# A change to a kernel

A Trainium2 kernel in Tile. Each change is traced through the code before it is run; then its result is given, and at the end why.

## The inputs

From the reference program:

~~~python
D_MODEL = 1024
BATCH = 1
SEQ = 512
DEPTH = 2
DN_HEADS = 8
DN_HEAD_DIM = 128
DN_WIDTH = DN_HEADS * DN_HEAD_DIM
DN_CONV = 4
DN_CHUNK = 64
DA_HEADS = 12
DA_HEAD_DIM = 64
DA_WIDTH = DA_HEADS * DA_HEAD_DIM
DA_PATTERNS = ((128, 1), (512, 4), (2048, 16))
DA_BLOCK = 128
ALIBI_MAX_EXP = 8.0
D_FF = 2816
MACARON_WEIGHT = 0.5
NORM_EPS = 1e-6
N_ADA = 9
IN_SPLITS = (3 * DN_WIDTH, DN_WIDTH, DN_HEADS, DN_HEADS,
             DA_WIDTH, DA_WIDTH, DA_WIDTH, D_MODEL, D_MODEL)
IN_COLS = 3 * DN_WIDTH + DN_WIDTH + 2 * DN_HEADS + 3 * DA_WIDTH + 2 * D_MODEL
kernel_name = "hybrid_deltanet_dilated_attn_macaron_adaln"
_drawn_inputs = setup_inputs
def setup_inputs(seed: int = 0) -> dict:
    key = jax.random.key(seed)
    ks = jax.random.split(key, 24)
    f32 = jnp.float32
    D = D_MODEL
    def nrm(k, shape, scale):
        return jax.random.normal(k, shape, f32) * scale
    x = nrm(ks[0], (BATCH, SEQ, D), 1.0)
    c = nrm(ks[1], (BATCH, D), 1.0)
    ada_w = nrm(ks[2], (DEPTH, D, N_ADA * D), 0.5 * D ** -0.5)
    ada_b = nrm(ks[3], (DEPTH, N_ADA * D), 0.02)
    ln_ffn1 = 1.0 + nrm(ks[4], (DEPTH, D), 0.02)
    ln_mix = 1.0 + nrm(ks[5], (DEPTH, D), 0.02)
    ln_ffn2 = 1.0 + nrm(ks[6], (DEPTH, D), 0.02)
    ffn1_wg = nrm(ks[7], (DEPTH, D, D_FF), D ** -0.5)
    ffn1_wu = nrm(ks[8], (DEPTH, D, D_FF), D ** -0.5)
    ffn1_wd = nrm(ks[9], (DEPTH, D_FF, D), D_FF ** -0.5)
    w_in = nrm(ks[10], (DEPTH, D, IN_COLS), D ** -0.5)
    conv_w = nrm(ks[11], (DEPTH, DN_CONV, 3 * DN_WIDTH), DN_CONV ** -0.5)
    a_log = jnp.log(jax.random.uniform(ks[12], (DEPTH, DN_HEADS), f32, 1.0, 16.0))
    dt = jnp.exp(jax.random.uniform(ks[13], (DEPTH, DN_HEADS), f32,
                                    math.log(1e-3), math.log(1e-1)))
    dt_bias = dt + jnp.log(-jnp.expm1(-dt))
    dn_norm = 1.0 + nrm(ks[14], (DEPTH, DN_HEAD_DIM), 0.02)
    w_a = nrm(ks[15], (DEPTH, DN_WIDTH, D), DN_WIDTH ** -0.5)
    w_b = nrm(ks[16], (DEPTH, DA_WIDTH, D), DA_WIDTH ** -0.5)
    w_o = nrm(ks[17], (DEPTH, D, D), D ** -0.5)
    ffn2_wg = nrm(ks[18], (DEPTH, D, D_FF), D ** -0.5)
    ffn2_wu = nrm(ks[19], (DEPTH, D, D_FF), D ** -0.5)
    ffn2_wd = nrm(ks[20], (DEPTH, D_FF, D), D_FF ** -0.5)
    final_norm = 1.0 + nrm(ks[21], (D,), 0.02)
    return {"x": x, "c": c, "ada_w": ada_w, "ada_b": ada_b,
            "ln_ffn1": ln_ffn1, "ln_mix": ln_mix, "ln_ffn2": ln_ffn2,
            "ffn1_wg": ffn1_wg, "ffn1_wu": ffn1_wu, "ffn1_wd": ffn1_wd,
            "w_in": w_in, "conv_w": conv_w, "a_log": a_log, "dt_bias": dt_bias,
            "dn_norm": dn_norm, "w_a": w_a, "w_b": w_b, "w_o": w_o,
            "ffn2_wg": ffn2_wg, "ffn2_wu": ffn2_wu, "ffn2_wd": ffn2_wd,
            "final_norm": final_norm}
def setup_inputs(seed=0):
    import zlib
    import numpy as np
    out = dict(_drawn_inputs(seed))
    spreads = {}
    factors = {'ln_ffn1': 8.0, 'ln_mix': 8.0, 'ln_ffn2': 8.0, 'dn_norm': 8.0, 'final_norm': 2.75}
    for name, (base, spread) in spreads.items():
        noise = np.random.default_rng([zlib.crc32(name.encode()), seed]).standard_normal(out[name].shape)
        drawn = base * np.exp(spread * noise) if base else spread * noise
        out[name] = __import__('jax').numpy.asarray(drawn.astype(out[name].dtype))
    for name, factor in factors.items():
        out[name] = (out[name] * factor).astype(out[name].dtype)
    return out
~~~

## The kernel

This version passes the check below. Parts that the changes do not touch are left out, as marked.

~~~python
import math
from contextlib import ExitStack
import concourse.bass as bass
import concourse.tile as tile
from concourse import mybir
from concourse._compat import with_exitstack
F32 = mybir.dt.float32
F32R = mybir.dt.float32r
I32 = mybir.dt.int32
AF = mybir.ActivationFunctionType
OP = mybir.AluOpType
AX = mybir.AxisListType
PSUM = bass.MemoryType.PSUM
DRAM = bass.MemoryType.DRAM
L = 2
D = 1024
S = 512
NF = 8
FF = 22
NT = 4
DH = 8
EPS = 1e-6
SUMS, SPREAD = 24, 50
NBIG = 75
CHUNKS = ((0, 8), (8, 16), (16, 22))
T_BA = 32
T_DA = 33
T_GA = 51
T_GB = 59
MIX = ([("head", i) for i in range(4)] + [("pair", 0), ("pair", 1), ("head", 4), ("pair", 2), ("head", 5),
                                          ("pair", 3), ("head", 6), ("pair", 4), ("head", 7), ("pair", 5)])
def ffn_order():
    seq = []
    gu = list(range(FF))
    nxt = 0
    for ci, (lo, hi) in enumerate(CHUNKS):
        ahead = min(hi + 1, FF)
        while nxt < ahead:
            seq.append(("gu", gu[nxt]))
            nxt += 1
        seq.append(("down", ci))
    return seq
@with_exitstack
def trunk(ctx: ExitStack, tc: tile.TileContext, x, c, ada_w, ada_b, ln, w_gu, w_dn, w_in, conv_w,
# ... lines 45 to 47 left out
    const = ctx.enter_context(tc.tile_pool(name="const", bufs=1))
    wp = ctx.enter_context(tc.tile_pool(name="wp", bufs=1))
    bigp = ctx.enter_context(tc.tile_pool(name="bigp", bufs=NBIG))
    dnp = ctx.enter_context(tc.tile_pool(name="dnp", bufs=1))
    sp = ctx.enter_context(tc.tile_pool(name="sp", bufs=2))
    psp = ctx.enter_context(tc.tile_pool(name="psp", bufs=8, space=PSUM))
    drp = ctx.enter_context(tc.tile_pool(name="drp", bufs=2, space=DRAM))
    uid = [0]
    def nm(s):
        uid[0] += 1
        return f"{s}_{uid[0]}"
    def big(s, shape=(128, 512), dt=F32):
        return bigp.tile(list(shape), dt, name=nm(s), tag="big")
    def bank(s, shape=(128, 512)):
        return psp.tile(list(shape), F32, name=nm(s), tag="ps")
    def small(s, shape, dt=F32, bufs=2):
        return sp.tile(list(shape), dt, name=nm(s), tag=s, bufs=bufs)
    V, A, P, T = nc.vector, nc.scalar, nc.gpsimd, nc.tensor
    cm = const.tile([128, 4, 128], F32, name="cm")
    triu, after, ident, onesm = (cm[:, i, :] for i in range(4))
    caT = [big("ca") for i in range(2)]
    h = [big("h") for k in range(NF)]
    lnt = const.tile([128, 3 * L, NF], F32, name="lnt")
    fin = const.tile([128, NF], F32, name="fin")
    adab = const.tile([128, L, 72], F32, name="adab")
    mod = const.tile([128, L, 72], F32, name="mod")
    acc2 = const.tile([128, L, 72, 2], F32, name="acc2")
    cw = const.tile([128, L, 24, 4], F32, name="cw")
    dnn = const.tile([128, L], F32, name="dnn")
    alog = const.tile([128, L, DH], F32, name="alog")
    dtb = const.tile([128, L, DH], F32, name="dtb")
# ... lines 79 to 89 left out
    def step(lane):
        q = lanes[lane]
        i = 0
        while i < len(q):
            if q[i][1] > 1:
                q[i][1] -= 1
            else:
                try:
                    q[i][1] = next(q[i][0]) or 1
                except StopIteration:
                    q.pop(i)
# ... lines 101 to 104 left out
    def run(lane, gen):
        lanes[lane].append([gen, 1])
    def tick():
        for n in lanes:
            step(n)
        ada_tick()
    def drain(*names):
        while any(lanes[n] for n in names):
            for n in lanes:
                step(n)
    units = []
    for l in range(L):
        for f in range(2):
            if f == 1:
                units.append((("in", l, T_BA), w_in[l, T_BA], 8))
                for kind, i in MIX:
                    for j in ((8, 0, 16) if kind == "head" else (T_DA, T_DA + 6, T_DA + 12)):
                        units.append((("in", l, j + i), w_in[l, j + i], 8))
                for o in range(8):
# ... lines 124 to 134 left out
            for kind, i in ffn_order():
                if kind == "gu":
                    for gu in range(2):
                        units.append((("gu", l, f, i, gu), w_gu[l, f, i, gu], 8))
                else:
                    lo, hi = CHUNKS[i]
                    for o in range(8):
                        units.append((("dn", l, f, i, o),
                                      w_dn[l, f, o][:, lo * 128:hi * 128], hi - lo))
    NRAW = 4
    st = {"load": 0, "split": 0, "use": 0, "ahead": 3}
    raws, splits = {}, {}
    def w_load():
        n = st["load"]
        if n >= len(units):
            return
        key, src, nk = units[n]
        r = wp.tile([128, nk, 128], F32, name=nm("wr"), tag="wr", bufs=NRAW)
        nc.sync.dma_start(out=r, in_=src.rearrange("p (k c) -> p k c", c=128))
        raws[n] = r
        st["load"] += 1
    def w_split():
        n = st["split"]
        while st["load"] <= n:
            w_load()
# ... lines 160 to 162 left out
        for k0 in range(0, nk, 4):
            m = min(4, nk - k0)
            wh, wl = big("wh", (128, m, 128), F32R), big("wl", (128, m, 128), F32R)
            A.activation(out=wh, in_=r[:, k0:k0 + m], func=AF.Copy)
            V.tensor_tensor(out=wl, in0=r[:, k0:k0 + m], in1=wh.bitcast(F32), op=OP.subtract)
            parts.append((wh, wl))
        splits[n] = [(parts[k // 4][0][:, k % 4, :], parts[k // 4][1][:, k % 4, :]) for k in range(nk)]
        st["split"] += 1
        w_load()
    def w_get(key, ahead=None):
        n = st["use"]
        ahead = st["ahead"] if ahead is None else ahead
        assert units[n][0] == key, (units[n][0], key)
        while st["split"] <= min(n + ahead, len(units) - 1):
            w_split()
        st["use"] += 1
        return splits.pop(n)
    Q = 4
    def mm_list(lst):
        for i, (ps, lhsT, rhs, start, stop) in enumerate(lst):
            T.matmul(ps, lhsT=lhsT, rhs=rhs, start=start, stop=stop)
            if i % Q == Q - 1:
                tick()
    def passes(w, xs, ks, sl=slice(0, S)):
        return ([(w[k][0], xs[k][0][:, sl]) for k in ks] + [(w[k][1], xs[k][0][:, sl]) for k in ks]
                + [(w[k][0], xs[k][1][:, sl]) for k in ks])
    def dense(key, xs):
        w = w_get(key)
        ps = bank("mm")
        lst = passes(w, xs, range(len(xs)))
        mm_list([(ps, a, b, i == 0, i == len(lst) - 1) for i, (a, b) in enumerate(lst)])
        return ps
    def dense_late(keys, xs):
        ws = [w_get(k_) for k_ in keys]
        pss = [bank("mm") for _ in keys]
        n = len(xs) - 1
        for w, ps in zip(ws, pss):
            lst = passes(w, xs, range(n))
            mm_list([(ps, a, b, i == 0, False) for i, (a, b) in enumerate(lst)])
        for w, ps in zip(ws, pss):
            lst = passes(w, xs, [n])
            mm_list([(ps, a, b, False, i == 2) for i, (a, b) in enumerate(lst)])
        return pss
    ada_seq = []
    for l in range(L):
# ... lines 208 to 215 left out
        ada_seq += [(l, c_, i) for c_ in cols for i in range(2)]
    ada = {"pos": 0, "load": 0, "cnt": 0, "rate": 0.0, "stop": len(ada_seq)}
    ada_raw = {}
    NADA = 4
    def ada_load():
        n = ada["load"]
        if n < len(ada_seq):
            l, col, i = ada_seq[n]
            r = big("ad")
            nc.sync.dma_start(out=r, in_=ada_w[l, col][:, 512 * i:512 * i + 512])
            ada_raw[n] = r
            ada["load"] += 1
    def ada_step(split=False):
        n = ada["pos"]
        while ada["load"] < min(n + (NADA if ada["rate"] > 0 else 1), ada["stop"]):
            ada_load()
        l, col, i = ada_seq[n]
        r = ada_raw.pop(n)
        acc = acc2[:, l, col, i:i + 1]
        if split:
            P.tensor_tensor(out=r, in0=r, in1=caT[i], op=OP.mult)
            A.activation(out=r, in_=r, func=AF.Copy, scale=0.5, accum_out=acc)
        else:
            V.scalar_tensor_tensor(out=r, in0=r, scalar=0.5, in1=caT[i], op0=OP.mult, op1=OP.mult,
                                   accum_out=acc)
        ada["pos"] += 1
    def ada_tick():
        if ada["rate"] <= 0 or ada["pos"] >= ada["stop"]:
            return
        ada["cnt"] += ada["rate"]
        while ada["cnt"] >= 1 and ada["pos"] < ada["stop"]:
            ada["cnt"] -= 1
            ada_step()
    def ada_need(l, g):
        sl = slice(8 * g, 8 * g + 8)
        last = max(i for i, (l_, c_, _) in enumerate(ada_seq) if l_ == l and sl.start <= c_ < sl.stop)
        while ada["pos"] <= last:
            ada_step()
        m = mod[:, l, sl]
        V.tensor_tensor(out=m, in0=acc2[:, l, sl, 0], in1=acc2[:, l, sl, 1], op=OP.add)
        V.tensor_tensor(out=m, in0=m, in1=adab[:, l, sl], op=OP.add)
        return m
    def rsqrt_ops(E, v, n, s, iters=3):
        y = small(s + "y", [128, n])
        yi = small(s + "i", [128, n], I32)
        vh = small(s + "h", [128, n])
        a = small(s + "a", [128, n])
        E.tensor_scalar(out=yi, in0=v.bitcast(I32), scalar1=-0.5, scalar2=float(0x5F3759DF),
                        op0=OP.mult, op1=OP.add)
        yield y
        E.tensor_scalar(out=vh, in0=v, scalar1=-0.5, scalar2=None, op0=OP.mult)
        yield y
        cur = yi.bitcast(F32)
        for _ in range(iters):
            E.tensor_tensor(out=a, in0=cur, in1=cur, op=OP.mult)
            yield y
            E.tensor_tensor(out=a, in0=a, in1=vh, op=OP.mult)
            yield y
            if E is P:
                E.tensor_scalar(out=a, in0=a, scalar1=1.5, scalar2=None, op0=OP.add)
                yield y
                E.tensor_tensor(out=y, in0=a, in1=cur, op=OP.mult)
            else:
                E.scalar_tensor_tensor(out=y, in0=a, scalar=1.5, in1=cur, op0=OP.add, op1=OP.mult)
            yield y
            cur = y
    def rsqrt_small(E, v, n, s):
        for y in rsqrt_ops(E, v, n, s):
            pass
        return y
    nacc = {}
    HALF = [slice(0, 256), slice(256, 512)]
    def norm_sq(k, sl=slice(0, S)):
        if k == 0:
            nacc["t"] = big("acc")
        sq = nacc["t"] if k == 0 else big("sq")
        A.activation(out=sq[:, sl], in_=h[k][:, sl], func=AF.Square)
        def add():
            if k:
                V.tensor_tensor(out=nacc["t"][:, sl], in0=nacc["t"][:, sl], in1=sq[:, sl], op=OP.add)
        return add
    def norm_acc(k):
        norm_sq(k)()
    class Norm:
        def __init__(self, t0, n):
            self.t0, self.n, self.acc = t0, n, nacc["t"]
        def sums(self):
            self.ps = bank("ns")
            self.b = self.ps[:, :128 * self.n] if self.n < NT else bank("nb")
            c0 = 128 * self.n if self.n < NT else 0
            for i in range(self.n):
                t = self.t0 + i
                T.matmul(self.ps[:, c0 + i:c0 + i + 1], lhsT=self.acc[:, 128 * t:128 * t + 128],
                         rhs=onesm[:, 0:1], start=True, stop=True)
            self.src = self.ps[:, c0:c0 + self.n]
        def newton(self):
            v = small("nv", [128, self.n])
            V.tensor_scalar(out=v, in0=self.src, scalar1=1.0 / D, scalar2=EPS, op0=OP.mult, op1=OP.add)
            yield
            it = rsqrt_ops(V, v, self.n, "nr")
            for y in it:
                self.r = y
                yield
        def spread(self):
            for i in range(self.n):
                T.matmul(self.b[:, 128 * i:128 * i + 128], lhsT=self.r[:, i:i + 1].to_broadcast([128, 128]),
                         rhs=ident, start=True, stop=True)
    def gains(l, i):
        sh, sc = ada_need(l, 3 * i), ada_need(l, 3 * i + 1)
        G = small("G", [128, NF], bufs=4)
        V.scalar_tensor_tensor(out=G, in0=sc, scalar=1.0, in1=lnt[:, 3 * l + i, :], op0=OP.add, op1=OP.mult)
        return G, sh
    def u_ops(k, u, sl, b, G, sh):
        n = sl.stop - sl.start
        y1, y = big("y1"), big("y")
        V.tensor_tensor(out=y1[:, :n], in0=h[k][:, sl], in1=b, op=OP.mult)
        A.activation(out=u[0][:, sl], in_=y1[:, :n], func=AF.Identity, scale=G, bias=sh)
        P.tensor_scalar(out=y[:, :n], in0=y1[:, :n], scalar1=G, scalar2=sh, op0=OP.mult, op1=OP.add)
        def low():
            V.tensor_tensor(out=u[1][:, sl], in0=y[:, :n], in1=u[0][:, sl].bitcast(F32), op=OP.subtract)
        return low
    def pull(gen, n=1):
        for _ in range(n):
            next(gen, None)
    def tail(keys, xs, gt, nxt):
        o0 = NF - len(keys)
        ws = [w_get(k_, ahead=len(keys) - 1 - i) for i, k_ in enumerate(keys)]
        pss = [bank("tl") for _ in keys]
        nk = len(xs)
        nws = [w_get(k_, ahead=0) for k_ in nxt[2]] if nxt else []
        def mms(j, hf):
            lst = passes(ws[j], xs, range(nk), HALF[hf])
            return [(pss[j][:, HALF[hf]], a, b, i == 0, i == len(lst) - 1) for i, (a, b) in enumerate(lst)]
        def upd(j, hf):
            o, sl = o0 + j, HALF[hf]
            V.scalar_tensor_tensor(out=h[o][:, sl], in0=pss[j][:, sl], scalar=gt[:, o:o + 1], in1=h[o][:, sl],
                                   op0=OP.mult, op1=OP.add)
            return norm_sq(o, sl)
        G, sh = gains(*nxt[:2]) if nxt else (None, None)
        adds = []
        for j in range(len(keys)):
# ... lines 357 to 373 left out
        if nxt is None:
# ... lines 375 to 379 left out
            n1.spread()
            for hf, n_ in ((0, n0), (1, n1)):
                for k in range(NF):
                    y = big("fy")
                    V.tensor_tensor(out=y[:, :256], in0=h[k][:, HALF[hf]], in1=n_.b, op=OP.mult)
                    A.activation(out=y[:, :256], in_=y[:, :256], func=AF.Copy, scale=fin[:, k:k + 1])
                    nc.sync.dma_start(out=out[k][:, HALF[hf]], in_=y[:, :256])
            return None
        pn = [bank("mm") for _ in nws]
        us = [(big("uh", dt=F32R), big("ul", dt=F32R)) for _ in range(NF)]
        def first(k, hf):
            for w, p in zip(nws, pn):
                for part in range(2):
                    T.matmul(p[:, HALF[hf]], lhsT=w[k][part], rhs=us[k][0][:, HALF[hf]],
                             start=k == 0 and part == 0, stop=False)
        def late(hf):
            return [(p[:, HALF[hf]], w[k][0], us[k][1][:, HALF[hf]], False, k == NF - 1)
                    for w, p in zip(nws, pn) for k in range(NF)]
        def uo(k, hf):
            return u_ops(k, us[k], HALF[hf], (n0, n1)[hf].b, G[:, k:k + 1], sh[:, k:k + 1])
# ... lines 400 to 430 left out
        low()
        while st["split"] < st["use"] + 3:
            w_split()
        for k in range(NF):
# ... lines 435 to 437 left out
    def start(l, keys):
# ... lines 439 to 450 left out
        def pieces(k):
            for i in range(4):
                ada_step(split=i % 2 == 1)
        pieces(0)
        nm_ = Norm(0, NT)
# ... lines 456 to 459 left out
        for k in range(NF):
# ... lines 461 to 471 left out
                            scalar2=adab[:, l, k:k + 1], op0=OP.add, op1=OP.add)
            V.tensor_tensor(out=G, in0=G, in1=lnt[:, 3 * l, k:k + 1], op=OP.mult)
            us.append((big("uh", dt=F32R), big("ul", dt=F32R)))
            nlow = u_ops(k, us[k], slice(0, S), nm_.b, G, sh)
            if low:
                low()
            low = nlow
            old = len(ws) - join.get(k, 0)
            for j, w in enumerate(ws):
                for q in range(k if j < old else 0, k + 1):
                    for part in range(2):
                        T.matmul(pss[j], lhsT=w[q][part], rhs=us[q][0], start=q == 0 and part == 0, stop=False)
        low()
        w_load()
        w_load()
        while st["split"] < st["use"] + 3:
            w_split()
        for w, ps in zip(ws, pss):
            mm_list([(ps, w[k][0], us[k][1], False, k == NF - 1) for k in range(NF)])
        return us, pss
    def split(y, s):
        hi, lo = big(s + "h", dt=F32R), big(s + "l", dt=F32R)
        A.activation(out=hi, in_=y, func=AF.Copy)
        V.tensor_tensor(out=lo, in0=y, in1=hi.bitcast(F32), op=OP.subtract)
        return hi, lo
    def ffn(l, f, us, pss, nxt):
        act = {}
        st["ahead"] = 3
        ada["rate"] = 0.34
        ada["stop"] = 144 if (l, f) == (0, 0) else len(ada_seq)
        seq = ffn_order()
        gt = None
        for kind, i in seq:
            if kind == "gu":
                pg = pss.pop(0) if pss else dense(("gu", l, f, i, 0), us)
                t = big("t")
                A.activation(out=t, in_=pg, func=AF.Tanh, scale=0.5)
                g2 = big("g2")
                V.scalar_tensor_tensor(out=g2, in0=t, scalar=1.0, in1=pg, op0=OP.add, op1=OP.mult)
                pu = pss.pop(0) if pss else dense(("gu", l, f, i, 1), us)
                y = big("ay")
                V.tensor_tensor(out=y, in0=g2, in1=pu, op=OP.mult)
                act[i] = split(y, "a")
            else:
                if gt is None:
                    g_ = ada_need(l, 6 * f + 2)
                    gt = small("gt", [128, NF])
                    V.tensor_scalar(out=gt, in0=g_, scalar1=0.25, scalar2=None, op0=OP.mult)
                lo, hi = CHUNKS[i]
                xs = [act.pop(j) for j in range(lo, hi)]
                last = i == len(CHUNKS) - 1
                st["ahead"] = 4 if last else 3
                o = 0
                while o < (NF - 3 if last else NF):
                    if last and o:
                        st["ahead"] = 3 + o
                    if last and o == 0:
                        pd = dense_late([("dn", l, f, i, q) for q in range(3)], xs)
                    else:
                        pd = [dense(("dn", l, f, i, o), xs)]
                    for p in pd:
                        V.scalar_tensor_tensor(out=h[o], in0=p, scalar=gt[:, o:o + 1], in1=h[o],
                                               op0=OP.mult, op1=OP.add)
                        if last:
                            norm_acc(o)
                        o += 1
        ada["rate"] = 0.0
        return tail([("dn", l, f, i, q) for q in range(NF - 3, NF)], xs, gt, nxt)
    def mixer(l, us, pss, nxt):
        hd = {}
        sc = {}
        def g_chain(pba):
            ba = big("ba")
            A.activation(out=ba, in_=pba, func=AF.Copy)
            yield 2
            pt = bank("bat", [128, NT, 16])
            for t in range(NT):
                T.transpose(pt[:, t, :], ba[:16, 128 * t:128 * t + 128], ident[:16, :16])
            yield
            eb = small("eb", [128, NT, DH])
            A.activation(out=eb, in_=pt[:, :, :DH], func=AF.Exp, scale=-1.0)
            xa = small("xa", [128, NT, DH])
            V.tensor_tensor(out=xa, in0=pt[:, :, DH:], in1=dtb[:, l:l + 1, :].to_broadcast([128, NT, DH]),
                            op=OP.add)
            na = small("na", [128, NT, DH])
            V.scalar_tensor_tensor(out=na, in0=xa, scalar=-1.0, in1=xa, op0=OP.mult, op1=OP.min)
            ea = small("ea", [128, DH])
            A.activation(out=ea, in_=alog[:, l, :], func=AF.Exp)
            en = small("en", [128, NT, DH])
            A.activation(out=en, in_=na, func=AF.Exp)
            V.tensor_scalar(out=eb, in0=eb, scalar1=1.0, scalar2=None, op0=OP.add)
            beta = small("beta", [128, NT, DH])
            V.reciprocal(out=beta, in_=eb)
            yield 2
            dn_ = small("dn_", [128, NT, DH])
            V.tensor_scalar(out=dn_, in0=en, scalar1=2.0, scalar2=None, op0=OP.add)
            V.reciprocal(out=dn_, in_=dn_)
            V.tensor_tensor(out=en, in0=en, in1=dn_, op=OP.mult)
            V.tensor_tensor(out=dn_, in0=en, in1=en, op=OP.mult)
            p = small("pl", [128, NT, DH])
            V.tensor_scalar(out=p, in0=dn_, scalar1=2.0 / 15, scalar2=None, op0=OP.mult)
            for n in (13, 11, 9, 7, 5, 3):
                V.scalar_tensor_tensor(out=p, in0=p, scalar=2.0 / n, in1=dn_, op0=OP.add, op1=OP.mult)
            V.scalar_tensor_tensor(out=p, in0=p, scalar=2.0, in1=en, op0=OP.add, op1=OP.mult)
            V.scalar_tensor_tensor(out=p, in0=xa, scalar=0.0, in1=p, op0=OP.max, op1=OP.add)
            g = small("g", [128, NT, DH])
            V.scalar_tensor_tensor(out=g, in0=p, scalar=-1.0, in1=ea[:, None, :].to_broadcast([128, NT, DH]),
                                   op0=OP.mult, op1=OP.mult)
            yield 4
            pg = bank("gs", [128, 3, NT, DH])
            for i, m in enumerate((triu, after, onesm)):
                T.matmul(pg[:, i], lhsT=m, rhs=g, start=True, stop=True)
            yield
            ex = small("ex", [128, 3, NT, DH])
            A.activation(out=ex, in_=pg, func=AF.Exp)
            neg = small("neg", [128, NT, DH])
            V.tensor_scalar(out=neg, in0=ex[:, 0], scalar1=-1.0, scalar2=None, op0=OP.mult)
            sc.update(beta=beta, g=g, eg=ex[:, 0], ed=ex[:, 1], el=ex[:, 2], neg=neg)
        def qkv(kind, hh, ps):
            base = {"q": 0, "k": 8, "v": 16}[kind]
            w = cw[:, l, base + hh, :]
            y = big("cy")
            A.activation(out=y, in_=ps, func=AF.Copy, scale=w[:, 3:4])
            yield
            for j in range(1, 4):
                V.scalar_tensor_tensor(out=y[:, j:], in0=ps[:, :S - j], scalar=w[:, 3 - j:4 - j],
                                       in1=y[:, j:], op0=OP.mult, op1=OP.add)
            yield 4
            t = big("ct")
            A.activation(out=t, in_=y, func=AF.Tanh, scale=0.5)
            yield 2
            s = big("cs" + kind)
            V.scalar_tensor_tensor(out=s, in0=t, scalar=1.0, in1=y, op0=OP.add, op1=OP.mult)
            if kind == "q":
                yield 2
                sq = big("sqq")
                A.activation(out=sq, in_=s, func=AF.Square)
                hd["sqq", hh] = sq
            hd[kind, hh] = s
        def head_prep(hh, MT, i, ds_m):
            while ("v", hh) not in hd or "neg" not in sc or (hh >= 4 and "inv" not in hd):
                yield
            kT, qT, vT, sqq = hd["k", hh], hd["q", hh], hd["v", hh], hd.pop(("sqq", hh))
            pk = bank("pk", [128, NT, 128])
            for t in range(NT):
                T.transpose(pk[:, t, :], kT[:, 128 * t:128 * t + 128], ident)
            gu = big("gu", (128, NT, 128))
            P.tensor_tensor(out=gu, in0=triu[:, None, :].to_broadcast([128, NT, 128]),
                            in1=sc["g"][:, :, hh:hh + 1].to_broadcast([128, NT, 128]), op=OP.mult)
            yield 2
            sqk = big("sqk", (128, NT, 128))
            A.activation(out=sqk, in_=pk, func=AF.Square)
            kt = big("kt", (128, NT, 128))
            A.activation(out=kt, in_=pk, func=AF.Copy)
            ss = small("ss", [128, 2 * NT])
            V.tensor_reduce(out=ss[:, :NT], in_=sqk, axis=AX.X, op=OP.add)
            pq = bank("pq")
            for t in range(NT):
                T.matmul(pq[:, t:t + 1], lhsT=sqq[:, 128 * t:128 * t + 128], rhs=onesm[:, 0:1],
                         start=True, stop=True)
            yield 2
            V.tensor_copy(out=ss[:, NT:], in_=pq[:, :NT])
            pd = bank("pd", [128, NT, 128])
            T.matmul(pd, lhsT=after, rhs=gu, start=True, stop=True)
            P.tensor_scalar(out=ss, in0=ss, scalar1=4 * EPS, scalar2=None, op0=OP.add)
            r = rsqrt_small(P, ss, 2 * NT, "hr")
            cc = small("cc", [128, NT])
            P.tensor_tensor(out=cc, in0=r[:, :NT], in1=r[:, :NT], op=OP.mult)
            P.tensor_tensor(out=cc, in0=cc, in1=sc["beta"][:, :, hh], op=OP.mult)
            ced = small("ced", [128, NT])
            P.tensor_tensor(out=ced, in0=cc, in1=sc["ed"][:, :, hh], op=OP.mult)
            ri = small("ri", [128, NT])
            P.tensor_tensor(out=ri, in0=ss[:, :NT], in1=r[:, :NT], op=OP.mult)
            P.tensor_scalar(out=ri, in0=ri, scalar1=0.5, scalar2=None, op0=OP.mult)
            rq = small("rq", [128, NT], bufs=9)
            P.tensor_scalar(out=rq, in0=r[:, NT:], scalar1=128 ** -0.5, scalar2=None, op0=OP.mult)
            hd["rq", hh] = rq
            yield 2
            E = big("E", (128, NT, 128))
# ... lines 651 to 681 left out
        def inverse(MT, X, W, ds_m, second):
            while second and "scan" not in hd:
                yield
            bt = dnp.tile([64, 32, 32], F32, name=nm("bt"), tag="bt")
            R = dnp.tile([64, 32, 32], F32, name=nm("R"), tag="R")
# ... lines 687 to 693 left out
            for j in range(31):
                n, m = 31 - j, j + 1
                tmp = dnp.tile([64, 256], F32, name=nm("tmp"), tag="tmp")
# ... lines 697 to 701 left out
            RT = dnp.tile([64, 32, 32], F32, name=nm("RT"), tag="bt")
# ... lines 703 to 705 left out
            for src in (R, RT):
                ds_ = drp.tile([4, 16, 32, 32], F32, name=nm("ds"), tag="ds2")
# ... lines 708 to 711 left out
            for ds_, dst, wide in zip(dss, (X, W), (False, True)):
                for b in range(4):
                    c0 = 32 * b if wide else 32 * (b % 2)
                    nc.sync.dma_start(out=dst[32 * b:32 * b + 32, :, c0:c0 + 32],
                                        in_=ds_[b].rearrange("g j i -> j g i"))
# ... lines 717 to 723 left out
            Y = big("Y", (128, 16, 32))
            A.activation(out=Y[32:64], in_=py[32:64], func=AF.Copy)
            V.tensor_copy(out=Y[96:128], in_=py[96:128])
            yield 2
# ... lines 728 to 738 left out
            for s in (0, 64):
                A.activation(out=X[s + 32:s + 64, :, 0:32], in_=p1[s + 32:s + 64], func=AF.Copy, scale=-1.0)
                V.tensor_scalar(out=W[s:s + 32, :, s + 32:s + 64], in0=p2[s:s + 32], scalar1=-1.0,
                                scalar2=None, op0=OP.mult)
            yield 3
            Ys = []
            for q in range(2):
# ... lines 746 to 752 left out
                Y = big("Y2", (128, 8, 64))
                (A.activation(out=Y[64:128], in_=py[64:128], func=AF.Copy) if q == 0 else
                 V.tensor_copy(out=Y[64:128], in_=py[64:128]))
                Ys.append(Y)
            yield 2
            for q in range(2):
# ... lines 759 to 762 left out
                yield
                (A.activation(out=W[0:64, 8 * q:8 * q + 8, 64:128], in_=pw[0:64], func=AF.Copy, scale=-1.0)
                 if q == 0 else
                 V.tensor_scalar(out=W[0:64, 8 * q:8 * q + 8, 64:128], in0=pw[0:64], scalar1=-1.0,
                                 scalar2=None, op0=OP.mult))
            yield 2
        def scan(heads, W):
            st_ = None
            n = len(heads)
            for t in range(NT):
                tt = slice(128 * t, 128 * t + 128)
                if t:
                    p1 = bank("p1", [128, 4, 128])
                    for i, hh in enumerate(heads):
                        T.matmul(p1[:, i, :], lhsT=hd["k", hh][:, tt], rhs=st_[:, i, :], start=True, stop=True)
                    yield 2
                    R = big("R", (128, 4, 128))
                    for i, hh in enumerate(heads):
                        V.scalar_tensor_tensor(out=R[:, i, :], in0=p1[:, i, :], scalar=sc["neg"][:, t, hh:hh + 1],
                                               in1=hd["vt", hh][:, t, :], op0=OP.mult, op1=OP.add)
                    po = bank("po", [128, 4, 128])
                    for i, hh in enumerate(heads):
                        T.matmul(po[:, i, :], lhsT=hd["q", hh][:, tt], rhs=st_[:, i, :], start=True, stop=True)
                    yield 2
                pw = bank("pw", [128, 4, 128])
                for i, hh in enumerate(heads):
                    T.matmul(pw[:, i, :], lhsT=W[:, 4 * i + t, :],
                             rhs=R[:, i, :] if t else hd["vt", hh][:, t, :], start=True, stop=True)
                if t:
                    o = big("o", (128, 4, 128))
                    for i, hh in enumerate(heads):
                        A.activation(out=o[:, i, :], in_=po[:, i, :], func=AF.Copy,
                                     scale=sc["eg"][:, t, hh:hh + 1])
                yield 2
                w = big("w", (128, 4, 128))
                A.activation(out=w, in_=pw, func=AF.Copy)
                yield 2
                if t < NT - 1:
                    pst = bank("pst", [128, 4, 128])
                    for i, hh in enumerate(heads):
                        T.matmul(pst[:, i, :], lhsT=hd["kt", hh][:, t, :], rhs=w[:, i, :], start=True, stop=True)
                    yield
                    new = big("st", (128, 4, 128))
                    if t == 0:
                        A.activation(out=new, in_=pst, func=AF.Copy)
                    else:
                        for i, hh in enumerate(heads):
                            V.scalar_tensor_tensor(out=new[:, i, :], in0=st_[:, i, :],
                                                   scalar=sc["el"][:, t, hh:hh + 1], in1=pst[:, i, :],
                                                   op0=OP.mult, op1=OP.add)
                    st_ = new
                po2 = bank("po2", [128, 4, 128])
                for i, hh in enumerate(heads):
                    T.matmul(po2[:, i, :], lhsT=hd["qk", hh][:, t, :], rhs=w[:, i, :], start=True, stop=True)
                yield 2
                if t:
                    V.tensor_tensor(out=o, in0=o, in1=po2, op=OP.add)
                else:
                    o = big("o", (128, 4, 128))
                    A.activation(out=o, in_=po2, func=AF.Copy)
                hd["o", heads[0], t] = o
                sq = big("osq", (128, 4, 128))
                A.activation(out=sq, in_=o, func=AF.Square)
                if t == 0:
                    hd["ss", heads[0]] = small("oss", [128, 4, NT])
                V.tensor_reduce(out=hd["ss", heads[0]][:, :, t], in_=sq, axis=AX.X, op=OP.add)
                if t == NT - 1:
                    hd["scan"] = True
            yield
            h0 = heads[0]
            rq = small("rqs", [128, 4, NT])
            for i, hh in enumerate(heads):
                P.tensor_copy(out=rq[:, i, :], in_=hd["rq", hh])
            ss = hd["ss", h0]
            P.tensor_tensor(out=ss, in0=ss, in1=rq, op=OP.mult)
            P.tensor_tensor(out=ss, in0=ss, in1=rq, op=OP.mult)
            P.tensor_scalar(out=ss, in0=ss, scalar1=1.0 / 128, scalar2=EPS, op0=OP.mult, op1=OP.add)
            r = rsqrt_small(P, ss.rearrange("p a b -> p (a b)"), 16, "or")
            ro = small("ro", [128, 4, NT])
            P.tensor_tensor(out=ro, in0=r.rearrange("p (a b) -> p a b", b=NT), in1=rq, op=OP.mult)
            yield 5
            for t in range(NT):
                o = hd["o", h0, t]
                V.tensor_tensor(out=o, in0=o, in1=ro[:, :, t:t + 1].to_broadcast([128, 4, 128]), op=OP.mult)
                if h0 == 0:
                    yield 3
                    od = drp.tile([128, 4, 128], F32, name=nm("od"), tag="od", bufs=4)
                    nc.sync.dma_start(out=od, in_=o)
                    hd["o", h0, t] = od
                yield
        def post(heads):
            if heads[0] == 0:
                for t in range(NT):
                    o = big("o", (128, 4, 128))
                    nc.sync.dma_start(out=o, in_=hd["o", 0, t])
                    hd["o", 0, t] = o
                yield 10
            for i, hh in enumerate(heads):
                pt = bank("pt", [128, NT, 128])
                for t in range(NT):
                    T.transpose(pt[:, t, :], hd["o", heads[0], t][:, i, :], ident)
                yield
                y = big("oy")
                V.scalar_tensor_tensor(out=y, in0=pt.rearrange("p a b -> p (a b)"), scalar=dnh[:, :],
                                       in1=hd["z", hh], op0=OP.mult, op1=OP.mult)
                hd["oa", hh] = split(y, "oa")
                yield
        def attn():
            items = [(p, qt, a) for p in range(6) for qt in range(NT) for a in range(2)]
            N = len(items)
            pr, it = {}, {}
            for i in range(N + 5):
                if 4 <= i < N + 4:
                    x = it[i - 4]
                    x["PT"] = big("PT", (128, NT, 128))
                    n_ = items[i - 4][1] + 1
                    A.activation(out=x["PT"][:, :n_, :], in_=x["pT"][:, :n_, :], func=AF.Copy)
                if 1 <= i < N + 1:
                    p, qt, a = items[i - 1]
                    x, n = it[i - 1], (qt + 1) * 128
                    ps, sn, mx = x["s"], big("sn"), small("mx", [128, 1])
                    V.tensor_tensor_reduce(out=sn[:, :n], in0=ps[:, :n], in1=pr[p]["al"][a][:, 512 - n:],
                                           op0=OP.add, op1=OP.min, scale=-0.125, scalar=3.0e38, accum_out=mx)
                    ls, rl = small("ls", [128, 1]), small("rl", [128, 1])
                    A.activation(out=sn[:, :n], in_=sn[:, :n], func=AF.Exp, scale=-1.0, bias=mx, accum_out=ls)
                    V.reciprocal(out=rl, in_=ls)
                    V.tensor_scalar(out=sn[:, :n], in0=sn[:, :n], scalar1=rl, scalar2=None, op0=OP.mult)
                    x["sn"] = sn
                yield
                if 3 <= i < N + 3:
                    p, qt, a = items[i - 3]
                    x = it[i - 3]
                    x["pT"] = bank("aT", [128, NT, 128])
                    for kt in range(qt + 1):
                        T.transpose(x["pT"][:, kt, :], x["sn"][:, kt * 128:kt * 128 + 128], ident)
                yield
                if 5 <= i < N + 5:
                    p, qt, a = items[i - 5]
                    x, r = it.pop(i - 5), pr[p]
                    if (qt, a) == (0, 0):
                        r["ob"] = bank("ob")
                    for kt in range(qt + 1):
                        T.matmul(r["ob"][64 * a:64 * a + 64, qt * 128:qt * 128 + 128],
                                 lhsT=r["v"][:, kt, 64 * a:64 * a + 64], rhs=x["PT"][:, kt, :],
                                 start=kt == 0, stop=kt == qt)
                    if (qt, a) == (NT - 1, 1):
                        o_ = big("ob")
                        A.activation(out=o_, in_=r["ob"], func=AF.Copy)
                        hd["ob", p] = o_
                if i < N:
                    p, qt, a = items[i]
                    if (qt, a) == (0, 0):
                        while ("av", p) not in hd:
                            yield
                        r = pr[p] = {"al": []}
                        r["al"] = hd["al", p]
                        pv = bank("pav", [128, NT, 128])
                        for t in range(NT):
                            T.transpose(pv[:, t, :], hd["av", p][:, 128 * t:128 * t + 128], ident)
                        r["v"] = big("avt", (128, NT, 128))
                        A.activation(out=r["v"], in_=pv, func=AF.Copy)
                    n = (qt + 1) * 128
                    ps = bank("as")
                    T.matmul(ps[:, :n], lhsT=hd["aq", p][64 * a:64 * a + 64, qt * 128:n],
                             rhs=hd["ak", p][64 * a:64 * a + 64, :n], start=True, stop=True)
                    it[i] = {"s": ps}
                yield
        st["ahead"] = 2
        dnh = small("dnh", [128, 1])
        V.tensor_scalar(out=dnh, in0=dnn[:, l:l + 1], scalar1=0.5, scalar2=None, op0=OP.mult)
        run("dn0", g_chain(pss.pop(0)))
        hs = drp.tile([NF, 128, S], F32, name=nm("hs"), tag="hs")
        for k in range(NF):
            nc.gpsimd.dma_start(out=hs[k], in_=h[k])
        grp = {}
        for kind, i in MIX:
            if kind == "head":
                if i % 4 == 0:
                    grp = dict(MT=dnp.tile([128, 16, 128], F32, name=nm("MT"), tag="MT"),
                               X=dnp.tile([128, 16, 64], F32, name=nm("X"), tag="X"),
                               W=dnp.tile([128, 16, 128], F32, name=nm("W"), tag="W"),
                               ds=drp.tile([4, 16, 32, 32], F32, name=nm("dsm"), tag="dsm"))
                for kd, base in (("k", 8), ("q", 0), ("v", 16)):
                    ps = pss.pop(0) if pss else dense(("in", l, base + i), us)
                    run("post", qkv(kd, i, ps))
                lane = f"dn{i // 4}"
                run(lane, head_prep(i, grp["MT"], i % 4, grp["ds"]))
                if i % 4 == 3:
                    run(lane, inverse(grp["MT"], grp["X"], grp["W"], grp["ds"], i > 4))
                    run(lane, scan(list(range(i - 3, i + 1)), grp["W"]))
            else:
                hd["al", i] = []
                for a_ in range(2):
                    b_ = big("al")
                    nc.sync.dma_start(out=b_, in_=alibi[2 * i + a_])
                    hd["al", i].append(b_)
                for b, kd in enumerate(("aq", "ak", "av")):
                    ps = dense(("in", l, T_DA + 6 * b + i), us)
                    s = big(kd)
                    A.activation(out=s, in_=ps, func=AF.Copy)
                    hd[kd, i] = s
                if i == 0:
                    run("at", attn())
        sg = []
        for o in range(8):
            ps = dense(("in", l, T_GB + o), us)
            t = big("sg")
            A.activation(out=t, in_=ps, func=AF.Tanh, scale=0.5)
            sg.append(t)
        drain("at")
        obs = [split(hd["ob", p], "ob") for p in range(6)]
        for o in range(8):
            ps = dense(("b", l, o), obs)
            V.scalar_tensor_tensor(out=sg[o], in0=sg[o], scalar=1.0, in1=ps, op0=OP.add, op1=OP.mult)
        for o in range(8):
            ps = dense(("in", l, 24 + o), us)
            t = big("zt")
            A.activation(out=t, in_=ps, func=AF.Tanh, scale=0.5)
            V.scalar_tensor_tensor(out=t, in0=t, scalar=1.0, in1=ps, op0=OP.add, op1=OP.mult)
            hd["z", o] = t
            if o % 4 == 3:
                run("dn1", post(list(range(o - 3, o + 1))))
        ga = []
        for o in range(8):
            ps = dense(("in", l, T_GA + o), us)
            t = big("ga")
            A.activation(out=t, in_=ps, func=AF.Tanh, scale=0.5)
            ga.append(t)
        drain("dn0", "dn1")
        oas = [hd["oa", i] for i in range(8)]
        ms = []
        for o in range(8):
            ps = dense(("a", l, o), oas)
            V.scalar_tensor_tensor(out=ga[o], in0=ga[o], scalar=1.0, in1=ps, op0=OP.add, op1=OP.mult)
            V.tensor_tensor(out=ga[o], in0=ga[o], in1=sg[o], op=OP.add)
            ms.append(split(ga[o], "m"))
        g_ = ada_need(l, 5)
        gt = small("gt", [128, NF])
        V.tensor_scalar(out=gt, in0=g_, scalar1=0.5, scalar2=None, op0=OP.mult)
# ... lines 1002 to 1006 left out
        while o < NF - 3:
            if o:
                st["ahead"] = 3 + o
            pd = (dense_late([("o", l, q) for q in range(3)], ms) if o == 0 else [dense(("o", l, o), ms)])
            for p in pd:
                V.scalar_tensor_tensor(out=h[o], in0=p, scalar=gt[:, o:o + 1], in1=h[o],
# ... lines 1013 to 1018 left out
        A.activation(out=t, in_=caT[i], func=AF.Tanh, scale=0.5)
        V.scalar_tensor_tensor(out=caT[i], in0=t, scalar=1.0, in1=caT[i], op0=OP.add, op1=OP.mult)
    cur = start(0, [("gu", 0, 0, i, q) for i in range(3) for q in range(2)])
    for l in range(L):
        cur = ffn(l, 0, *cur, (l, 1, [("in", l, T_BA), ("in", l, 8), ("in", l, 0), ("in", l, 16)]))
        cur = mixer(l, *cur, (l, 2, [("gu", l, 1, i, q) for i in range(2) for q in range(2)]))
        cur = ffn(l, 1, *cur, (l + 1, 0, [("gu", l + 1, 0, i, q) for i in range(2) for q in range(2)])
                  if l + 1 < L else None)
def kernel(x, c, ada_w, ada_b, ln_ffn1, ln_mix, ln_ffn2, ffn1_wg, ffn1_wu, ffn1_wd, w_in, conv_w,
           a_log, dt_bias, dn_norm, w_a, w_b, w_o, ffn2_wg, ffn2_wu, ffn2_wd, final_norm):
# ... lines 1029 to 1035 left out
    def cols(w):
        l_, k_, m_ = w.shape
        return np.ascontiguousarray(
            w.reshape(l_, k_ // 128, 128, m_ // 128, 128).transpose(0, 3, 2, 1, 4)).reshape(
                l_, m_ // 128, 128, k_)
    def per_part(v):
        v = np.asarray(v)
        v = v.reshape(v.shape[:-1] + (v.shape[-1] // 128, 128))
        return np.ascontiguousarray(np.moveaxis(v, -1, 0))
# ... lines 1045 to 1051 left out
    for f in range(2):
        for i, nme in enumerate("gu"):
            gu[:, f, :, i] = cols(ins[f"w{nme}{f + 1}"])
    arrays["w_gu"] = gu
# ... lines 1056 to 1062 left out
    arrays["dn_norm"] = np.ascontiguousarray(np.asarray(dn_norm).T)
    for n_ in ("w_a", "w_b", "w_o"):
        arrays[n_] = cols(ins[n_])
    arrays["final_norm"] = per_part(final_norm)
    i_ = np.arange(128)[:, None]
# ... lines 1068 to 1079 left out
    for name, a in arrays.items():
        a = np.ascontiguousarray(a)
        feed[f"in_{name}_dram"] = a
        args.append(nc.dram_tensor(f"in_{name}_dram", a.shape, mybir.dt.from_np(a.dtype), kind="ExternalInput").ap())
    args.append(nc.dram_tensor("out_0_dram", (NF, 128, S), F32, kind="ExternalOutput").ap())
# ... lines 1085 to 1093 left out
~~~

## The check

Each version is built for the chip and then run in the instruction-level simulator with its race detector on. The run must end, and the outputs must be finite and agree with the reference within bounds. A version can fail by a data race, a semaphore race, a deadlock, NaN or inf, wrong values, a read of memory that it has not written, or a refusal by the build. The simulator fills memory that was never written with NaN and refuses most reads of bytes that still belong to an earlier tile. Tile gives a tile its slot at its first write; tiles of one tag take their slots in the order in which the code first writes them, while other ready work may be reordered; a deadlock over slots is found when the kernel is built.

## Change 1, to the kernel above

~~~diff
--- before.py
+++ after.py
@@ -497,7 +497,7 @@
     def ffn(l, f, us, pss, nxt):
         act = {}
         st["ahead"] = 3
-        ada["rate"] = 0.34
+        ada["rate"] = 0.42
         ada["stop"] = 144 if (l, f) == (0, 0) else len(ada_seq)
         seq = ffn_order()
         gt = None
@@ -521,6 +521,8 @@
                 xs = [act.pop(j) for j in range(lo, hi)]
                 last = i == len(CHUNKS) - 1
                 st["ahead"] = 4 if last else 3
+                if last:
+                    ada["rate"] = 0.0
                 o = 0
                 while o < (NF - 3 if last else NF):
                     if last and o:
@@ -535,7 +537,6 @@
                         if last:
                             norm_acc(o)
                         o += 1
-        ada["rate"] = 0.0
         return tail([("dn", l, f, i, q) for q in range(NF - 3, NF)], xs, gt, nxt)
     def mixer(l, us, pss, nxt):
         hd = {}
@@ -543,7 +544,7 @@
         def g_chain(pba):
             ba = big("ba")
             A.activation(out=ba, in_=pba, func=AF.Copy)
-            yield 2
+            yield 4
             pt = bank("bat", [128, NT, 16])
             for t in range(NT):
                 T.transpose(pt[:, t, :], ba[:16, 128 * t:128 * t + 128], ident[:16, :16])
@@ -618,7 +619,7 @@
             gu = big("gu", (128, NT, 128))
             P.tensor_tensor(out=gu, in0=triu[:, None, :].to_broadcast([128, NT, 128]),
                             in1=sc["g"][:, :, hh:hh + 1].to_broadcast([128, NT, 128]), op=OP.mult)
-            yield 2
+            yield 8 if hh == 4 else 2
             sqk = big("sqk", (128, NT, 128))
             A.activation(out=sqk, in_=pk, func=AF.Square)
             kt = big("kt", (128, NT, 128))
@@ -796,7 +797,7 @@
                 yield 2
                 w = big("w", (128, 4, 128))
                 A.activation(out=w, in_=pw, func=AF.Copy)
-                yield 2
+                yield 4
                 if t < NT - 1:
                     pst = bank("pst", [128, 4, 128])
                     for i, hh in enumerate(heads):
@@ -906,9 +907,7 @@
                                  lhsT=r["v"][:, kt, 64 * a:64 * a + 64], rhs=x["PT"][:, kt, :],
                                  start=kt == 0, stop=kt == qt)
                     if (qt, a) == (NT - 1, 1):
-                        o_ = big("ob")
-                        A.activation(out=o_, in_=r["ob"], func=AF.Copy)
-                        hd["ob", p] = o_
+                        hd["ob", p] = split(r["ob"], "ob")
                 if i < N:
                     p, qt, a = items[i]
                     if (qt, a) == (0, 0):
@@ -970,7 +969,7 @@
             A.activation(out=t, in_=ps, func=AF.Tanh, scale=0.5)
             sg.append(t)
         drain("at")
-        obs = [split(hd["ob", p], "ob") for p in range(6)]
+        obs = [hd["ob", p] for p in range(6)]
         for o in range(8):
             ps = dense(("b", l, o), obs)
             V.scalar_tensor_tensor(out=sg[o], in0=sg[o], scalar=1.0, in1=ps, op0=OP.add, op1=OP.mult)
~~~

### Trace

1. The hunks in order.
 - a: `ada["rate"]` goes from 0.34 to 0.42 in `ffn`. This touches the rate of `"ad"` tiles (tag `big`) and `acc2`.
 - b, c: the rate becomes 0.0 before the last down chunk's matmuls, not after them.
 - d: `g_chain` waits 4 ticks, not 2, between `ba` and bank `bat`.
 - e: `head_prep` waits 8 ticks for head 4, between writing bank `pk` and reading it.
 - f: `scan` waits 4 ticks after `w`, before `pst`.
 - g, h: `attn` splits bank `r["ob"]` at once into two F32R `big` tiles. `obs` takes those pairs, and the F32 copy disappears.

2. Hunk a, `ffn(0, 0)`. `stop` is 144. `start` ran `pieces`, four steps a column. If it ran for all eight columns, `pos` is 32; the callers of `pieces` after the first are left out. Six gate/up products come from `pss`, so 38 dense calls remain. Each has 24 matmuls and 6 ticks, which is 228 ticks. Chunks 0 and 1 give 16 dense calls, 96 ticks. At 0.42 the 324 ticks give 136 steps, and 112 are needed, so the lane reaches 144. Falling short would do no harm to values either, because `ada_need` runs `while ada["pos"] <= last: ada_step()` before reading `acc2`.

3. `ffn(0, 1)`. Four products come from `pss`, leaving 40 dense calls: 240 + 96 = 336 ticks, 141 steps, so `pos` goes from 144 to about 285. `ada_load` has then reached 288. Is a loaded piece lost when the rate drops to zero? `ada_step` pops `ada_raw[n]`, and its load loop tests only `ada["load"] < min(n + 1, stop)`, which is false for a piece already loaded. The pop finds it. The next `ffn` sets the rate again and finishes. The order of `ada_seq` is partly left out, but no index or column changes with the rate.

4. Hunks b and c. Do idle `"ad"` tiles pin slots? At most three prefetched tiles stay (`NADA` is 4). With the rate on, that many prefetched pieces would also be present during the last chunk, and they stay through `tail` in both forms. They also precede the chunk's later tiles, so their slots are already assigned. No new demand comes from this. `ada_tick` returns on `ada["rate"] <= 0`, so no step runs in the chunk.

5. Hunk d. `ba` is one `big` tile held two ticks longer. `sc.update(...)` comes at the end of `g_chain`, and `head_prep` loops while `"neg" not in sc`. No consumer can read `sc["g"]` early. The delay only postpones the generator.

6. Hunk e. `yield 8 if hh == 4 else 2` parses as a yield of the conditional value, so `step` gets 8 or 2. The bank `pk` and the tile `gu` stay live for 8 ticks. Can the eight PSUM slots lock? Near head 4's preparation the tick work is one dense bank (`mm`), `ob`, one `as`, one `aT`, and from the other lane at most `po` with `pw`, or an inverse product pair. With `pk` that is 7. A `pav` can join when a pair opens, since `aT` is still live there and the earlier `as` has been read: 8. That is at the limit and not over it by this count. Parts of `inverse` are left out, so its exact banks cannot be listed.

7. Would `pk` hold a bank for ever? Its readers are `sqk` and `kt`, whose first writes follow earlier `big` tiles in order. Those tiles depend on banks already handed out, as long as the live count does not pass eight. No ring shows in the printed lines.

8. Hunk f. At the new wait, `pw` has been read into `w`, and `po` was read into `o` before. No bank crosses the longer wait. What crosses is `w`, `o` and the state, plus the heads' `k`, `q`, `vt`, `kt`, `qk`. Four turns add 8 ticks to a scan. The second inverse waits for `"scan" not in hd`, and `"scan"` is set at `t == NT - 1`, later but still set. `post` for heads 0 to 3 is queued on `dn1` behind the z products, long after.

9. Hunk g, legality. `split(y, s)` issues `A.activation(out=hi, in_=y)` and then `V.tensor_tensor(out=lo, in0=y, in1=hi.bitcast(F32))`. The Trainium skill's PSUM page allows a Vector instruction one PSUM tensor input; here only `y` is in PSUM, and `hi` is in SBUF. ScalarE also reads PSUM. Both outputs are 4-byte SBUF tiles of 512 columns.

10. Do the two engines collide on the bank? `lo` needs `hi`, so Vector's read waits for ScalarE's completion. The TensorE writes are all issued before the split at `(qt, a) == (NT - 1, 1)`. The reused bank waits for both readers through the tile's release, which covers all accessors. Every half and column block of `ob` is written by then: `a` 0 and 1, `qt` 0 to 3.

11. Values and names. `hi` rounds the same fp32 number and `lo` is the same difference, since the deleted copy was fp32 to fp32. `hd["ob", p]` is now a tuple, and its only printed reader is `obs`. `drain("at")` precedes that read, so all six keys exist. `passes` indexes `xs[k][0]` and `[1]`, which fits.

12. Slots of tag `big`, 75 of them. Does keeping two tiles per pair lock? With attention starting at tick 0, the pairs' `av` arrive near ticks 0, 18, 54, 90, 126 and 162. Pair 5 ends near 200, in the sixth or seventh gate product. Around tick 188, tiles whose release needs later tiles are: `caT` 2, `us` 16, heads 4–7 20, split `ob` 10, `al` 2, `avt` 1, `sg` 5. That is 56. Weights (12), `sn` (3), `PT` (2), `aq`/`ak` (2) and an inverse temporary bring program order to about 76. That passes 75, so does it hang? The split weights can be consumed into a free bank, and `sn` goes to PSUM by transpose. Those releases need no new `big` tile, so the blocked first write gets a slot.

13. The earlier busy stretch, near tick 70: heads 0–3 20, scan tiles about 7, heads 4 and 5 9, pair 2 with the next `al` 7, split `ob` 4, `us` 16, `caT` 2. That is 65 pinned, with about 10 left for weights and attention tiles that drain themselves. `ob` adds 2 here, and hunk f keeps the heads' 20 tiles up to 8 ticks longer. After `drain("at")`, both forms hold 12 split tiles. The margin is estimated, because `head_prep` and the lane table are partly left out.

14. Weighing. Values, operand rules and ordering close. The remaining exposure is a slot ring at build, in tag `big` or `ps`, and the counts show pressure without a closed ring. The riskiest new access is Vector's PSUM read of `r["ob"]`, closed by its dependence on `hi` in `split`. The forecast is a pass, with deadlock as the alternative.

Verdict before the run: it passes the check (chance of passing: 75 in 100).

### Result

The version deadlocked.

~~~text
DeadlockException: Deadlock detected!
Tile cy_1497_6344 (needed by I-6345, InstActivation from kernel.py::595) is waiting for a slot of tag 'big' of pool 'bigp' (bufs=75); all of that tag's slots are held by E_1488_6317, PT_1481_6293, ak_1430_6094, al_1373_5878, al_1374_5880, aq_1406_5992, avt_1299_5514, avt_1458_6205, ca_1_78, ca_2_79, csk_1006_4475, csk_1201_5176, csk_1350_5787, csk_875_3924, csk_895_4006, csk_948_4230, csq_1021_4541, csq_1232_5280, csq_1384_5916, csq_876_3926, csq_919_4100, csq_970_4323, kt_1037_4617, kt_1395_5961, kt_1461_6215, kt_897_4017, kt_938_4200, kt_986_4403, o_1437_6111, o_1445_6163, obh_1236_5301, obh [cut]
Tile pm_1502_6372 (needed by I-6373, InstMatmult from kernel.py::668) is waiting for a slot of tag 'ps' of pool 'psp' (bufs=8); all of that tag's slots are held by aT_1490_6324, as_1499_6354, mm_1455_6193, mm_1496_6339, ob_1363_5842, p1_1501_6367, po2_1487_6312, pv_1489_6319.
Tile wr_1525_6454 (needed by I-6455, InstDMACopy from kernel.py::153) is waiting for a slot of tag 'wr' of pool 'wp' (bufs=4); all of that tag's slots are held by wr_1411_6002, wr_1435_6104, wr_1454_6191, wr_1495_6337.
If the tiles on a line above must be live at the same time, raise bufs= for their tag or give some of them another tag.
  line 1087, in kernel: with tile.TileContext(nc) as tc:
~~~

## Trying a fix

Line one shows `cy_1497_6344`, a `qkv` tile, waiting for one of the 75 `big` slots; its list is cut after the first `obh`. `ob_1363_5842`, `avt_1299_5514` and `avt_1458_6205` place attention between pairs 2 and 3, so pairs 0 and 1 hold four split tiles where the old copy held two. `o_1437_6111` and `o_1445_6163` fit a scan near its middle, with `hd` of heads 0-3 still pinned. Hunk g sets off the overrun, and hunks d and f likely hold those heads longer. Banks `mm_1455_6193`, `aT_1490_6324` and `as_1499_6354`, on line two, drain into later `big` tiles, hence `pm_1502_6372` waits too; `wr_1525_6454` waits on splits, which write `big` tiles. Steps 12 and 13 counted this pressure but trusted those drains. A repair needs over two slots: the mixer's `ahead` of 2 keeps three units of four tiles, and 1 keeps two.

~~~diff
--- before.py
+++ after.py
@@ -927,5 +927,5 @@
                     it[i] = {"s": ps}
                 yield
-        st["ahead"] = 2
+        st["ahead"] = 1
         dnh = small("dnh", [128, 1])
         V.tensor_scalar(out=dnh, in0=dnn[:, l:l + 1], scalar1=0.5, scalar2=None, op0=OP.mult)
~~~

One unit fewer is split in advance, so four `big` slots come free at the blocked write, against the two that the early `ob` split adds. `w_get` still splits every unit before its use, so values and key order stay. The longer waits of hunks d, e and f may cost further slots before the scan ends, and all eight banks were held in the message. A ring in `ps`, or a later one in `big`, is the remaining risk; a pass is more likely. Chance of passing: 77 in 100.

The patched version deadlocked.

~~~text
DeadlockException: Deadlock detected!
Tile st_1555_6559 (needed by I-6560, InstTensorScalarPtr from kernel.py::811) is waiting for a slot of tag 'big' of pool 'bigp' (bufs=75); all of that tag's slots are held by PT_1538_6514, ak_1425_6084, al_1368_5868, al_1369_5870, al_1546_6538, al_1547_6540, aq_1401_5982, avt_1453_6195, ca_1_78, ca_2_79, csk_1001_4465, csk_1196_5166, csk_1345_5777, csk_1527_6476, csk_870_3914, csk_890_3996, csk_943_4220, csq_1016_4531, csq_1227_5270, csq_1379_5906, csq_871_3916, csq_914_4090, csq_965_4313, ct_1543_6528, cy_1522_6451, cy_1554_6557, kt_1390_5951, kt_1456_6205, o_1432_6101, o_1440_6153, o_1514_64 [cut]
Tile wr_1583_6662 (needed by I-6663, InstDMACopy from kernel.py::153) is waiting for a slot of tag 'wr' of pool 'wp' (bufs=4); all of that tag's slots are held by wr_1449_6181, wr_1490_6327, wr_1520_6444, wr_1552_6550.
[cut]
~~~

### A second try, on top of the first

The first try fell short: `cy_1497` gets its slot and the block comes later, in the same scan. `st_1555_6559`, a Vector write at line 811, lacks a `big` slot. `o_1514` with `o_1432` and `o_1440` marks turn 2, so the `k` and `q` of heads 0-3 stay pinned, while `csk_1527`, `ct_1543` and `cy_1554` of head 6 have arrived. Hunk f's added ticks come to six by that turn and let this work overtake the scan. `wr_1583_6662` waits behind raw weights whose splits need `big`. The lists are cut. That line of hunk f is the fault and goes back to 2. `al_1546` and `al_1547` serve pair 4, loaded three dense calls before attention can open it: they can wait until its `av` is made.

~~~diff
--- before.py
+++ after.py
@@ -798,5 +798,5 @@
                 w = big("w", (128, 4, 128))
                 A.activation(out=w, in_=pw, func=AF.Copy)
-                yield 4
+                yield 2
                 if t < NT - 1:
                     pst = bank("pst", [128, 4, 128])
@@ -951,4 +951,9 @@
                     run(lane, scan(list(range(i - 3, i + 1)), grp["W"]))
             else:
+                for b, kd in enumerate(("aq", "ak", "av")):
+                    ps = dense(("in", l, T_DA + 6 * b + i), us)
+                    s = big(kd)
+                    A.activation(out=s, in_=ps, func=AF.Copy)
+                    hd[kd, i] = s
                 hd["al", i] = []
                 for a_ in range(2):
@@ -956,9 +961,4 @@
                     nc.sync.dma_start(out=b_, in_=alibi[2 * i + a_])
                     hd["al", i].append(b_)
-                for b, kd in enumerate(("aq", "ak", "av")):
-                    ps = dense(("in", l, T_DA + 6 * b + i), us)
-                    s = big(kd)
-                    A.activation(out=s, in_=ps, func=AF.Copy)
-                    hd[kd, i] = s
                 if i == 0:
                     run("at", attn())
~~~

The scan reaches turn 2 six ticks sooner, before head 6 has filled as many slots, and two `al` slots stay free for the 18 ticks of a pair's three products. With the four slots from `ahead`, this outweighs the extra `ob` tiles. No tick falls between setting `hd["av", i]` and `hd["al", i]`, so `attn` cannot miss the key. Hunks d and e still shift other tiles, and a later ring in `big` or `ps` could show; a pass is likely. Chance of passing: 82 in 100.

The patched version passed the check.

The run confirms that the second try's two edits, the wait of 2 and the later `al` loads, together with the first try's `ahead` of 1 let the build finish. Only the `ahead` was run without the others, and it deadlocked; the patched version was not run on a chip. It cures the fault, giving up hunk f and one unit of weight lookahead; hunks d, e and g stay. Correction: "reaches turn 2 six ticks sooner" is four, six at its `st` write. "That line of hunk f is the fault" says too much: the runs show that the demand on `big` was too high, but do not separate the share of hunk f from those of hunks d, e and g. The messages' lists are cut and the lane table and parts of `head_prep` are left out, so the exact slot count at each block cannot be checked.

## Why change 1 failed

The check's text gives the rule: tiles of one tag get slots at their first write, in code order, so one blocked write holds up every later first write of its tag, and banks that only those tiles drain stay held. Before the change, a finished pair held one F32 `ob` and the scan waited 2 ticks after `w`, and the build found a slot for every tile. Hunk g makes that two tiles per finished pair, and hunk f keeps the scanned heads' tiles while later heads and pairs fill more; the first run blocked on a `big` tile with all 75 slots held.

On a chip. The build stops while the instructions are being ordered, so no program exists and nothing reaches a chip.

The trace in hindsight. Step 12 went wrong. It summed to about 76 against 75, then closed with "Those releases need no new `big` tile". `sn` is released by `T.transpose(x["pT"]...)`, which needs a bank, and the earlier bank is freed only by `x["PT"] = big("PT", ...)`, a `big` tile. Those lines are printed. Step 7's "No ring shows" rested on the same omission.

Step 13 looked near the right stretch and counted 65 pinned. It left "about 10" for weights and attention, though step 12 itself gives weights 12 and `sn` with `PT` 5 more, which makes 82. "Drain themselves" assumed a free bank.

Step 8 noted that the scan grows longer, and step 13 that the heads' tiles stay up to 8 ticks more, but neither added what the later heads fill meanwhile. The second run stopped there.

Step 6 allowed one dense bank. `qkv` runs in a lane and keeps its bank over yields while the next `dense` fills another, which the code shows.

To carry over. When a change keeps more tiles of a nearly full tag or lengthens a lane's wait, sum both tags at the most crowded overlap, with what other lanes add during the wait, and do not call a tile self-draining if its release needs a slot of the other full tag.
